# A change to a kernel

A Trainium2 kernel in raw Bass. Each change is traced through the code before it is run; then its result is given, and at the end why.

## The inputs

From the reference program:

~~~python
D_MODEL = 1024
BATCH = 1
SEQ = 256
DEPTH = 2
CHUNK = 64
Q_BLOCK = 128
HEAD_DIM = 64
ROPE_DIM = HEAD_DIM // 4
ROPE_THETA = 500000.0
RMS_EPS = 1e-6
A_HEADS = D_MODEL // (2 * HEAD_DIM)
A_WIDTH = A_HEADS * HEAD_DIM
B_HEADS = D_MODEL // (4 * HEAD_DIM)
B_QK_WIDTH = B_HEADS * 2 * HEAD_DIM
B_VDIM = 2 * HEAD_DIM
B_WIDTH = B_HEADS * B_VDIM
C_WIDTH = D_MODEL // 2
CONV_W = 3
D_HEADS = D_MODEL // (2 * HEAD_DIM)
D_WIDTH = D_HEADS * HEAD_DIM
D_LEFT_CHUNKS = 8
D_BAND = (D_LEFT_CHUNKS + 1) * CHUNK
REL_CLIP = 128
X_HEADS = 4
X_HEAD_DIM = D_MODEL // X_HEADS
N_MEM = 256
D_FF = 2816
N_EVEN = (DEPTH + 1) // 2
N_ODD = DEPTH // 2
EVEN_SIZES = (A_WIDTH, A_WIDTH, A_WIDTH, A_HEADS, B_QK_WIDTH, B_QK_WIDTH, B_WIDTH)
ODD_SIZES = (C_WIDTH, C_WIDTH, C_WIDTH, D_WIDTH, D_WIDTH, D_WIDTH)
EVEN_IN = 3 * A_WIDTH + A_HEADS + 2 * B_QK_WIDTH + B_WIDTH
ODD_IN = 3 * C_WIDTH + 3 * D_WIDTH
EVEN_MIX = A_WIDTH + B_WIDTH
ODD_MIX = C_WIDTH + D_WIDTH
DEPTH_2 = 1
def setup_inputs(seed=0):
    out = dict(first_inputs(seed))
    for name, value in second_inputs(seed + 1).items():
        if name != "x":
            out[name + "_2"] = value
    return out
def setup_inputs(seed=0):
    import zlib
    import numpy as np
    out = dict(_drawn_inputs(seed))
    spreads = {}
    factors = {'odd_qk_gains': 8.0,
     'x_qk_gains': 5.368,
     'norm_mix_2': 8.0,
     'sinks_2': 40.457,
     'lam_re_2': 64.0,
     'lam_im_2': 52.568,
     'log_step_2': 60.296,
     'b_re_2': 64.0,
     'b_im_2': 64.0,
     'c_re_2': 64.0,
     'c_im_2': 64.0,
     'norm_ffn_2': 3.965,
     'norm_final_2': 7.986}
    for name, (base, spread) in spreads.items():
        noise = np.random.default_rng([zlib.crc32(name.encode()), seed]).standard_normal(out[name].shape)
        drawn = base * np.exp(spread * noise) if base else spread * noise
        out[name] = jnp.asarray(drawn.astype(out[name].dtype))
    for name, factor in factors.items():
        out[name] = (out[name] * factor).astype(out[name].dtype)
    return out
~~~

## The kernel

This version passes the check below. Parts that the changes do not touch are left out, as marked.

~~~python
import math
from contextlib import ExitStack
import numpy as np
import concourse.bass as bass
from concourse import mybir
F32 = mybir.dt.float32
F32R = mybir.dt.float32r
I32 = mybir.dt.int32
ALU = mybir.AluOpType
ACT = mybir.ActivationFunctionType
AX = mybir.AxisListType.X
P = 128
# ... lines 13 to 19 left out
NRAW = 5
# ... lines 21 to 57 left out
    def done(self, *items, step=1):
        self.value += step
        for item in items:
            self.now[item] = self.value
        return self.handle, step
    def at(self, item):
        return self.handle, (1 if self.known is None else self.known[item])
# ... lines 65 to 69 left out
    def wait_ge(self, sem, value):
        if self.seen.get(id(sem), 0) < value:
            self.seen[id(sem)] = value
            self.queue.wait_ge(sem, value)
# ... lines 74 to 84 left out
class Kernel:
    def __init__(self, nc, D, ctx, known):
        self.nc, self.D, self.ctx = nc, D, ctx
        self.S = Names()
# ... lines 89 to 92 left out
        S = self.S
        s = self.sems
        (S.dense, S.turned, S.scored, S.mixed, S.driven, S.projected, S.whi, S.xhi, S.squared, S.normed_a, S.silu, S.ahi,
         S.exped, S.copied_a, S.raw_score, S.gate, S.act_own, S.wlo, S.xlo, S.summed, S.rstd, S.normed_d, S.product,
# ... lines 97 to 99 left out
        S.x_in = ((s["x00"], s["x01"]), (s["x10"], s["x11"]))
        S.loaded = tuple(s[f"w{i}"] for i in range(NRAW))
        S.masks, S.cst, S.ln_rows, S.rows, S.sm, S.bl, S.mem, S.rel, S.cl, S.gf, S.cum, S.dec = (
            s[n] for n in ("masks", "cst", "ln_rows", "rows", "sm", "bl", "mem", "rel", "cl", "gf", "cum", "dec"))
        S.alibi = (s["al0"], s["al1"])
        S.keys = {"ka": s["ka"], "km": s["km"]}
        S.spilled = tuple(s[f"sp{i}"] for i in range(4))
        S.tab = (s["tab0"], s["tab1"])
        S.out = (s["out0"], s["out1"])
        self.plan, self.first, self.at, self.place = [], {}, {}, {}
# ... lines 110 to 113 left out
    def memory(self):
# ... lines 115 to 119 left out
        self.hT = [sb(f"hT{i}", [P, 8, 256], F32R) for i in range(2)]
# ... lines 121 to 172 left out
        self.banks = [self.ctx.enter_context(self.nc.psum_tensor(f"b{i}", [P, 512], F32)) for i in range(8)]
# ... lines 174 to 176 left out
    def stat(self, item, n):
        if item not in self.stats:
            self.stats[item] = (self.stat_n, n)
            self.stat_n += n
            assert self.stat_n <= 1600, self.stat_n
        a, n0 = self.stats[item]
        assert n0 == n, item
        return self.st[:, a:a + n]
# ... lines 185 to 194 left out
    def gain(self, i):
        return self.gcol[:, i:i + 1]
# ... lines 197 to 204 left out
def both(T, k0=0):
    return lambda kt, t: tuple(a[:, k0 + kt, t * P:(t + 1) * P] for a in T)
def wide(T, k0=0):
    return lambda kt: tuple(a[:, k0 + kt, :] for a in T)
def flat(T, k0, n):
    return [a[:, k0:k0 + n, :].rearrange("p k t -> p (k t)") for a in T]
class Gemm:
# ... lines 212 to 216 left out
    def cut(self, tiles):
        self.tiles, self.n = tiles, len(tiles)
        self.begin = [sum(tiles[:n]) for n in range(self.n)]
class Ffn:
    def __init__(self, name, g0, l, w_in, w_out, F, gated, scale, before):
        self.name, self.g0, self.l, self.w_in, self.w_out = name, g0, l, w_in, w_out
        self.F, self.gated, self.scale, self.before = F, gated, scale, before
# ... lines 224 to 233 left out
FFNS = (
    Ffn("f0", 0, 0, "ffn1_w_in", "ffn1_w_out", 2816, True, 0.5, None),
# ... lines 236 to 243 left out
BY_ACT = ("kv00", "kv01", "bq", "bk", "aq", "ak")
# ... lines 245 to 251 left out
LAM_INIT = 0.8 - 0.6 * math.exp(-0.3 * 0)
def gemms(K):
    S, G = K.S, {}
    hT, oT, mT = K.hT, K.oT, K.mT
# ... lines 256 to 262 stand in the diff
        add(name, both(hT), 8, ("even_w_in", 0), c0, normed("e"))
    for name, c0 in (("dq", 1536), ("dk", 2048), ("dv", 2560)):
        add(name, both(hT), 8, ("odd_w_in", 0), c0, normed("o"))
    for name, c0 in (("cc", 512), ("ch", 1024), ("cb", 0)):
        add(name, wide(hT), 8, ("odd_w_in", 0), c0, normed("o"), True)
    for l in range(2):
        for c in range(4):
            add(f"kv{l}{c}", both(mT), 8, ("x_w_kv", l), 512 * c, normed(f"m{l}"))
        for c in range(2):
            add(f"xq{l}{c}", both(hT), 8, ("x_w_q", l), 512 * c, normed(f"x{l}"))
            add(f"xo{l}{c}", both(oT), 8, ("x_w_o", l), 512 * c, turned_rows(f"x{l}0", f"x{l}1"))
    for c in range(2):
# ... lines 275 to 279 left out
        add(f"ssm{c}", both(hT, 4), 4, ("w_o_ssm_2", 0), 512 * c, lambda kt: S.alo.at(("o", "ys", kt // 2)))
        add(f"glu{c}", wide(mT), 4, ("w_glu_2", 0), 512 * c, lambda kt: S.alo.at(("o", "zin", kt)), True)
    for name, c0 in (("sqa", 0), ("sqm", 1280), ("su", 768)):
        add(name, wide(hT), 8, ("w_in_2", 0), c0, normed("s"), True)
    for c in range(6):
        add(f"gate{c}", both(hT), 8, ("w_in_2", 0), 2048 + 512 * c, normed("s"))
    for f in FFNS:
        for c in range(f.nch):
            cols = ((256 * c, 256), (f.F + 256 * c, 256)) if f.gated else ((512 * c, 512),)
            G[f"{f.name}up{c}"] = Gemm(f"{f.name}up{c}", both(hT), 8, (f.w_in, f.l), cols, normed(f.name))
# ... lines 290 to 295 left out
def attentions(K):
# ... lines 297 to 299 left out
    def own(name, out_cols, first_out):
        return Attention(name, lambda h, t: qT[rows(h), h // 2, t * P:(t + 1) * P], lambda h, nk: kT[rows(h), h // 2, 0:nk],
                         lambda h, kt: vsb[:, kt, 64 * h:64 * h + 64], out_cols, first_out)
    def shared(name, qd, kd, vd, first_out, sink):
        return Attention(name, lambda h, t: qd[rows(h), h // 2, t * P:(t + 1) * P],
                         lambda h, nk: kd[rows(h), int(h // 4 != h % 2), 0:nk],
                         lambda h, kt: vd[:, kt, 64 * (h // 4):64 * (h // 4) + 64], 0, first_out, sink)
# ... lines 307 to 310 left out
def pe_program(K, G, A):
    S, T = K.S, K.nc.tensor
    pe = Engine(T)
    ident, banks = K.ident, K.banks
    free = [()] * 8
    turn_n, pair_n, pairs = [0], [0], [((0, 2), (1, 3))]
    def open_bank(b):
        for event in free[b]:
            pe.wait_ge(*event)
        free[b] = ()
# ... lines 321 to 339 left out
    def gemm_piece(g, n, pair=None, first=None, last=None):
        first, last = (n == 0 if first is None else first), (n == g.n - 1 if last is None else last)
        k0, nk = g.begin[n], g.tiles[n]
        hi, lo, j = piece(g.W[0], g.W[1], k0, nk, g.cols)
        K.at[g.name, n] = j
# ... lines 345 to 347 left out
        for kk in range(nk):
            kt = k0 + kk
            begins, ends = first and kk == 0, last and kk == nk - 1
            pe.wait_ge(*g.ready(kt))
            if g.turned:
                for m in range(4):
                    cs = slice(P * m, P * m + P)
                    open_bank(pair[m // 2])
                    ins = products(banks[pair[m // 2]][:, 256 * (m % 2):256 * (m % 2) + 256], (hi[:, kk, cs], lo[:, kk, cs]),
                                   g.acts(kt), begins and m % 2 == 0, ends, True)
                    if ends and m == 1:
                        ins.then_inc(*S.dense.done((g.name, 0)))
            else:
                for t in range(2):
                    open_bank(pair[t])
                    ins = products(banks[pair[t]][:, 0:g.width], g.acts(kt, t), (hi[:, kk, :], lo[:, kk, :]), begins, ends)
# ... lines 364 to 366 left out
    def gemm(name, after0, after1, pair=None, beside={}):
# ... lines 368 to 372 left out
        free[K.place[name][0]], free[K.place[name][1]] = (after0,), (after1,)
# ... lines 374 to 377 left out
    def x_ready(stage, t, n):
        return S.x_in[t][n].at(0) if stage is None else S.added.at((stage, t, n))
    def norm_turns(name, before, from_x, groups=range(4)):
        for g in groups:
            b = 6 + g % 2
            open_bank(b)
            for i in range(2):
                for t in range(2):
                    kt = 2 * g + i
                    if from_x:
                        pe.wait_ge(*x_ready(before, t, kt // 4))
                        src = K.x
                    else:
                        pe.wait_ge(*(S.normed_a if t else S.normed_d).at(name))
# ... lines 392 to 398 stand in the diff
        return S.copied_a.at(("raw", name, 0)), S.copied_a.at(("raw", name, 1))
    def head_turn(name, width=512):
        for t in range(2):
            b = turn_bank()
            K.place["h", name, t] = b
            pe.wait_ge(*(S.copied_a.at(("raw", name, t)) if name == "aq" else S.headed.at((name, t, "ready"))))
# ... lines 405 to 407 left out
            free[b] = (head_copied(name, t),)
    def out_turn(name, cols, src, ready, groups=(0, 1)):
        for g in groups:
# ... lines 411 to 418 left out
            free[b] = (S.alo.at(("o", name, g)),)
    def prob_turn(name, i, n):
# ... lines 421 to 431 left out
        free[b] = (S.copied_a.at(("p", name, i)),)
    def probs_ready(name, i):
        pe.wait_ge(*S.copied_a.at(("p", name, i)))
    def score(a, i, ready):
# ... lines 436 to 444 left out
        free[b] = (S.biased.at((a.name, i)),)
    def weigh(a, i, ready):
# ... lines 447 to 452 left out
        for k, h in enumerate(heads):
            for kt in range(nkt):
                ins = T.matmul(banks[7][:, 64 * h:64 * h + 64], K.pT[K.buf(a.name, i)][:, (k * nkt + kt) * P:(k * nkt + kt + 1) * P],
                               a.values(h, kt), start=(kt == 0), stop=(kt == nkt - 1))
        ins.then_inc(*S.mixed.done((a.name, i)))
        if i in (1, 5):
            free[7] = (S.weighed.at((a.name, t)),)
    def ffn(f, extra={}, following=None):
# ... lines 461 to 463 left out
        def turn(c):
            for g in range(f.per // 2):
# ... lines 466 to 476 left out
                free[b] = (S.alo.at((f.name, c, g)),)
# ... lines 478 to 502 left out
        last, groups = f.nch - 1, range(f.per // 2)
# ... lines 504 to 514 left out
        for n in range(2):
            for c in (last - 1, last):
                for g in groups:
# ... lines 518 to 520 left out
                if n == 0 and c == last:
                    for t in range(2):
                        free[2 * t] = (S.added.at((f.name, t, 0)),)
                if n == 1 and c == last - 1 and following:
                    norm_turns(following, f.name, True, (0, 1))
        for t in range(2):
            free[2 * t + 1] = (S.added.at((f.name, t, 1)),)
    def project_x(stage, strips, following, order=(0, 1, 2, 3), beside={}):
        at = 0
        for half in range(2):
            for c in range(2):
                for i in range(2):
# ... lines 533 to 535 left out
                    if (half, c, i) == (1, 1, 0):
                        norm_turns(following, stage, True, (0, 1))
                    at += 1
                if half:
                    pair = K.place[f"{strips}{c}"]
                    for t in range(2):
                        free[pair[t]] = (S.added.at((stage, t, c)),)
    def row_turn():
        pe.wait_ge(*S.ln_rows.at(0))
        T.transpose(banks[4][:, 0:80], K.rows[0:80, :], K.cst[0:80, 0:80]).then_inc(*S.turned.done("rows"))
        free[4] = (S.copied_d.at("gains"),)
# ... lines 547 to 558 left out
        free[b] = (S.trig.at("raw"),)
# ... lines 560 to 585 left out
        free[b] = (S.scan.at("z"),)
# ... lines 587 to 728 left out
    def second():
# ... lines 730 to 738 left out
        free[b] = (S.copied_a.at("spread"),)
        def keys_piece(name, n):
# ... lines 741 to 745 left out
            for kk in range(4):
                kt = 4 * n + kk
                open_bank(pair[0])
                ins = products(banks[pair[0]][:, 0:256], (hi[:, kk, 0:P], lo[:, kk, 0:P]), wide(K.hT)(kt), kt == 0, kt == 7)
                if kt == 7:
                    ins.then_inc(*S.dense.done((name, 0)))
            for kk in range(4):
                kt = 4 * n + kk
                open_bank(pair[1])
                for t in range(2):
                    ins = products(banks[pair[1]][:, P * t:P * t + P], both(K.hT)(kt, t), (hi[:, kk, P:256], lo[:, kk, P:256]),
                                   kt == 0 and t == 0, kt == 7, True)
            ins.then_inc(*S.dense.done(("w", j), *([(name, 1)] if n else [])))
            if n:
                free[pair[0]], free[pair[1]] = (S.copied_d.at((name, 0)),), (S.copied_a.at((name, 1)),)
        def mixed_piece(name, n):
# ... lines 762 to 765 left out
            if n == G[name].n - 1:
                for t in range(2):
                    free[K.place[name][t]] = ((S.gate.at((int(name[4]), t)) if name[:4] == "gate" else
# ... lines 769 to 772 left out
        def outputs_turn(J):
# ... lines 774 to 779 left out
            free[b] = (S.proj.at(J),)
        def drive(k):
# ... lines 782 to 791 left out
            free[b] = (S.back.at(k),)
        def project(k):
# ... lines 794 to 802 left out
            if jj == 3:
                free[6] = (S.scan.at(("z", J)),)
# ... lines 805 to 840 left out
    def mem_turns(l, groups):
        return lambda: norm_turns(f"m{l}", None, False, groups)
    pe.wait_ge(*S.cst.at(0))
    norm_turns("f0", None, True, (0,))
    row_turn()
    norm_turns("f0", None, True, (1,))
# ... lines 847 to 856 left out
def act_program(K, G, A):
    S, E, D = K.S, K.nc.scalar, K.D
    act = Engine(E)
    banks = K.banks
    done = [0]
    def weights(upto):
        while done[0] < min(upto + 1, len(K.plan)):
# ... lines 864 to 869 left out
            E.activation(K.whi[j % NSPLIT][:, 0:n], K.raw[j % NRAW][:, 0:n], ACT.Copy).then_inc(*S.whi.done(j))
# ... lines 871 to 877 left out
    def x_ready(stage, t, n):
        return S.x_in[t][n].at(0) if stage is None else S.added.at((stage, t, n))
# ... lines 880 to 882 left out
            for t in range(2):
                cs = slice(512 * n, 512 * n + 512)
                act.wait_ge(*ready(t, n))
                E.activation(junk[2 * n + t] if junk else K.O[:, t, cs], src[:, t, cs], ACT.Square,
                             accum_out=ss[:, t, n:n + 1]).then_inc(*S.squared.done((name, t, n)))
    def second_row(name, src):
        act.wait_ge(*S.rstd.at((name, 1)))
        E.activation(K.O[:, 1, :], src[:, 1, :], ACT.Copy, scale=K.stat(("y", name), 2)[:, 1:2]).then_inc(*S.normed_a.done(name))
    def turned_halves(name, g0, dst, groups=range(4)):
        for g in groups:
            b = 6 + g % 2
            act.wait_ge(*S.turned.at(("h", name, g)))
            for i in range(2):
                ins = E.activation(dst[0][:, 2 * g + i, :], banks[b][:, 256 * i:256 * i + 256], ACT.Copy, scale=K.gain(g0 + 2 * g + i))
            ins.then_inc(*S.xhi.done(("h", name, g)))
    def out_halves(name, k0, groups=(0, 1), gain=None):
        for g in groups:
            act.wait_ge(*S.turned.at(("o", name, g)))
            E.activation(flat(K.oT, k0 + 2 * g, 2)[0], banks[K.place["o", name, g]][:, :], ACT.Copy,
                         scale=K.gain(gain) if gain else 1.0).then_inc(*S.ahi.done(("o", name, g)))
    def copied(name, *dst):
        for t in range(2):
            act.wait_ge(*S.dense.at((name, t)))
            E.activation(dst[t], banks[K.place[name][t]][:, 0:512], ACT.Copy).then_inc(*S.copied_a.done((name, t)))
    def head_squares(name, rows=None, after=None):
        if after:
            act.wait_ge(*S.summed.at(("heads", after)))
        for t in range(2):
# ... lines 911 to 914 left out
            E.activation(junk, banks[K.place[name][t]][:, 0:512], ACT.Square,
                         scale=K.stat(("y", rows), 2)[:, t:t + 1] if rows else 1.0).then_inc(*S.squared.done((name, t)))
    def raw_copy(name):
        for t in range(2):
            E.activation(K.sqj[t], banks[K.place[name][t]][:, 0:512], ACT.Copy).then_inc(*S.copied_a.done(("raw", name, t)))
    def head_copy(name, dst, k0, gains):
        n = len(gains)
        for t in range(2) if name in BY_ACT else (1,):
            act.wait_ge(*S.turned.at(("head", name, t)))
            src = banks[K.place["h", name, t]][:, 0:512].rearrange("p (k n) -> p k n", k=4)
            for i in range(n):
                ins = E.activation(dst[:, k0 + i:k0 + 4:n, t * P:(t + 1) * P], src[:, i:4:n, :], ACT.Copy, scale=gains[i])
# ... lines 927 to 941 left out
    def probs(name, i):
        act.wait_ge(*S.turned.at(("p", name, i)))
        E.activation(K.pT[K.buf(name, i)], banks[K.place["p", name, i]][:, :], ACT.Copy).then_inc(*S.copied_a.done(("p", name, i)))
    def x_squares(name, before, halves):
        squares(name, K.x, lambda t, n: x_ready(before, t, n), halves)
    def ffn(f, beside={}, extra={}, following=None, gain=0):
        def high(c):
            for g in range(f.per // 2):
                act.wait_ge(*S.turned.at(("a", f.name, c, g)))
                E.activation(flat(K.oT, f.k0(c) + 2 * g, 2)[0], banks[K.place["a", f.name, c, g]][:, :],
                             ACT.Copy).then_inc(*S.ahi.done((f.name, c, g)))
# ... lines 953 to 955 left out
        last, groups = f.nch - 1, f.per // 2
        for c in range(f.nch):
            for p in pieces(f"{f.name}up{c}"):
                if p == 1 and c:
                    high(c - 1)
                if c == 0 and p == 1:
                    turned_halves(f.name, f.g0, K.hT, (2, 3))
# ... lines 963 to 966 left out
            for t in range(2):
# ... lines 968 to 973 left out
                if f.gated:
                    ins = E.activation(s[:, 0:256], bank[:, 0:256], ACT.Silu, scale=rs)
                else:
                    ins = E.activation(s, bank[:, :], ACT.Relu, scale=rs)
# ... lines 978 to 985 left out
        weights(first + 3 * groups - 1 + AHEAD)
        if following:
            turned_halves(following, gain, K.hT, (0, 1))
            x_squares(following, f.name, (0,))
        weights(first + 4 * groups - 1 + AHEAD)
    def project_x(stage, strips, following, gain, order=(0, 1, 2, 3), beside={}):
        at = 0
        for half in range(2):
            for c in range(2):
                for i in range(2):
# ... lines 996 to 998 left out
                    if at == 6:
                        x_squares(following, stage, (0,))
                    at += 1
        turned_halves(following, gain, K.hT, (0, 1))
    def mem_squares(l):
        squares(f"m{l}", K.M, lambda t, n: S.mem.at(l))
    def step_sizes():
        act.wait_ge(*S.trig.at("raw"))
        E.activation(K.SM[:, 0, :], K.stat("raw", 64)[:, 48:64], ACT.Exp).then_inc(*S.act_own.done("dt"))
    def angles():
        act.wait_ge(*S.trig.at("angles"))
        E.activation(K.stat("sin", 32), K.stat("ang", 32), ACT.Sin).then_inc(*S.act_own.done("sin"))
        act.wait_ge(*S.trig.at("shifted"))
        E.activation(K.stat("cos", 32), K.stat("na", 32), ACT.Sin).then_inc(*S.act_own.done("cos"))
        act.wait_ge(*S.trig.at("rate"))
        E.activation(K.SM[:, 1, :], K.stat("w0", 16), ACT.Exp).then_inc(*S.act_own.done("mag"))
    def even():
        act.wait_ge(*S.copied_d.at("all gains"))
        x_squares("e", "f0", (0, 1))
# ... lines 1018 to 1020 left out
        turned_halves("e", 8, K.hT)
# ... lines 1022 to 1024 left out
        for p in pieces("bk"):
            if p == 0:
                head_copy("kv00", K.xkT, 0, [K.gain(114), K.gain(115)])
# ... lines 1028 to 1031 left out
        for p in pieces("bv"):
            if p == 0:
                head_squares("bk", None, "bq")
                head_copy("bq", K.qT[:, 4:8, :], 0, [K.gain(125)])
        strip("af", 2)
        na, l2 = K.M[0:8, 1, 768:1024], K.stat("lam", 2)
        def decays():
            act.wait_ge(*S.trig.at("lam"))
            E.activation(l2, l2, ACT.Exp).then_inc(*S.act_own.done("lam"))
            act.wait_ge(*S.scan.at("na"))
            E.activation(na, na, ACT.Exp).then_inc(*S.act_own.done("exp"))
            act.wait_ge(*S.act_own.latest())
            E.activation(na, na, ACT.Ln, bias=1.0).then_inc(*S.act_own.done("ln"))
# ... lines 1045 to 1048 left out
        def diff_square(t, last):
            act.wait_ge(*S.mixed.at(("eB", last)))
            E.activation(K.O[:, t, 512:1024], banks[7][:, :], ACT.Copy).then_inc(*S.act_own.done())
            E.activation(K.Sb[3] if t else K.pT[3], banks[7][:, :], ACT.Square).then_inc(*S.squared.done(("eB", t)))
        def query_sums(t):
# ... lines 1054 to 1058 left out
            ins.then_inc(*S.act_own.done(("bias", t)))
# ... lines 1060 to 1116 left out
    def cross(l):
# ... lines 1118 to 1126 left out
        def raw_scores(i):
            act.wait_ge(*S.scored.at((X, i)))
            E.activation(K.Sb[i % 4], banks[K.place["s", X, i]][:, :], ACT.Copy, scale=0.0625).then_inc(*S.raw_score.done((X, i)))
# ... lines 1130 to 1153 left out
    def odd():
# ... lines 1155 to 1158 left out
        turned_halves("o", 48, K.hT)
# ... lines 1160 to 1162 left out
        for p in pieces("dk"):
            if p == 0:
                head_copy("kv10", K.xkT, 0, [K.gain(118), K.gain(119)])
                head_squares("dq")
        for p in pieces("dv"):
            if p == 0:
                head_copy("dq", K.qT, 0, [K.gain(122)])
# ... lines 1170 to 1173 left out
        for p in pieces("cc"):
            if p == 0:
                head_copy("dk", K.kT, 0, [K.gain(123)])
# ... lines 1177 to 1194 left out
        for p in pieces("kv11"):
            if p == 0:
                probs("oA", 3)
                for m in range(2):
                    act.wait_ge(*S.conv.at(("o", m)))
                    E.activation(flat(K.oT, 2 * m, 2)[0], rows(4 + 2 * m), ACT.Copy).then_inc(*S.ahi.done(("o", "oc", m)))
# ... lines 1201 to 1210 left out
        head_copy("kv11", K.xkT, 4, [K.gain(118), K.gain(119)])
# ... lines 1212 to 1215 left out
    def second():
        rs = K.stat(("y", "s"), 2)
        for p in pieces("su"):
            if p == 0:
                x_squares("s", "f3", (1,))
                turned_halves("s", 80, K.hT, (2, 3))
        act.wait_ge(*S.turned.at("spread"))
        E.activation(K.spread, banks[K.place["spread"]][:, 0:256], ACT.Copy).then_inc(*S.copied_a.done("spread"))
        def values(name, i):
            act.wait_ge(*S.dense.at((name, 1)))
            for t in range(2):
                ins = E.activation(K.kT[:, 4 + i, P * t:P * t + P], banks[K.place[name][1]][:, P * t:P * t + P], ACT.Copy,
                                   scale=rs[:, t:t + 1])
            ins.then_inc(*S.copied_a.done((name, 1)))
        def gate(c, opened=False):
            for t in range(2):
# ... lines 1232 to 1234 left out
                E.activation(K.gates[c // 2][:, t, 512 * (c % 2):512 * (c % 2) + 512], banks[K.place[f"gate{c}"][t]][:, :],
                             ACT.Sigmoid if opened else ACT.Copy,
                             scale=rs[:, t:t + 1]).then_inc(*S.gate.done((c, t), *([(c, t, "open")] if opened else [])))
# ... lines 1238 to 1244 left out
        for s, (name, n) in enumerate(MIXED):
# ... lines 1246 to 1266 left out
            if s in ZIN_AT:
                for J in ZIN_AT[s]:
                    act.wait_ge(*S.scan.at(("z", J)))
                    E.activation(zin[:, J, :], zin[:, J, :], ACT.Gelu_apprx_tanh).then_inc(*S.act_own.done(("gelu", J)))
                for J in ZIN_AT[s]:
                    act.wait_ge(*S.act_own.at(("gelu", J)))
                    E.activation(K.mT[0][:, J, :], zin[:, J, :], ACT.Copy).then_inc(*S.ahi.done(("o", "zin", J)))
# ... lines 1274 to 1277 left out
        E.activation(K.stat("warm", 2)[:, 1:2], K.stat("warm", 2)[:, 0:1], ACT.Sigmoid).then_inc(*S.act_own.done())
# ... lines 1279 to 1284 left out
        for m in range(2):
            act.wait_ge(*S.product.at(("glu", m)))
            E.activation(flat(K.hT, 4 + 2 * m, 2)[0], K.qT[:, 4 + 2 * m:6 + 2 * m, :].rearrange("p a b -> p (a b)"),
                         ACT.Copy).then_inc(*S.ahi.done(("o", "ys", m)))
# ... lines 1289 to 1303 left out
        for a in range(2):
            E.dma_start(K.rows[120:122, 64 * a:64 * a + 64], D["even_qk_gains"][0, 0:2]).then_inc(*S.rows.done(0, step=16))
            E.dma_start(K.rows[122:124, 64 * a:64 * a + 64], D["odd_qk_gains"][0]).then_inc(*S.rows.done(0, step=16))
            E.dma_start(K.rows[125:127, 64 * a:64 * a + 64], D["even_qk_gains"][0, 2:4]).then_inc(*S.rows.done(0, step=16))
    def mem_halves(l, groups):
# ... lines 1309 to 1315 stand in the diff
    turned_halves("f0", 0, K.hT, (1,))
    weights(1)
    ffn(FFNS[0], {(0, 2): lambda: x_squares("f0", None, (0,)), (2, 1): step_sizes, (3, 0): angles}, {
        4: lambda: mem_squares(0), 6: lambda: second_row("m0", K.M), 7: mem_halves(0, (0, 1)), 8: mem_halves(0, (2, 3))})
    even()
    cross(0)
    ffn(FFNS[1], {}, {2: lambda: mem_squares(1), 4: lambda: second_row("m1", K.M), 5: mem_halves(1, (0, 1)), 6: mem_halves(1, (2, 3))},
        "f2", 40)
# ... lines 1324 to 1331 left out
    for n in range(2):
        act.wait_ge(*S.final.at((0, n)))
        cs = slice(512 * n, 512 * n + 512)
        E.activation(K.O[:, 0, cs], K.O[:, 0, cs], ACT.Copy, scale=K.stat(("y", "end"), 2)[:, 0:1]).then_inc(*S.normed_a.done(("end", n)))
        act.wait_ge(*S.normed_a.at(("end", n)))
        E.dma_start(D["out"].rearrange("b (t p) d -> t p (b d)", p=P)[0][:, cs], K.O[:, 0, cs]).then_inc(*S.out[0].done(n, step=16))
def dve_program(K, G, A):
    S, V = K.S, K.nc.vector
    dve = Engine(V)
    banks = K.banks
    done = [0]
    def weights(upto):
        while done[0] < min(upto + 1, len(K.plan)):
# ... lines 1345 to 1348 left out
            V.tensor_tensor(K.wlo[j % NSPLIT][:, 0:n], K.raw[j % NRAW][:, 0:n], K.whi[j % NSPLIT][:, 0:n].bitcast(F32),
                            ALU.subtract).then_inc(*S.wlo.done(j))
# ... lines 1351 to 1397 left out
            before()
            for t in range(2):
                V.scalar_tensor_tensor(out=y[:, t:t + 1], in0=u[:, t:t + 1], scalar=1.5, in1=y[:, t:t + 1], op0=ALU.add,
                                       op1=ALU.mult).then_inc(*(S.rstd.done((name, t)) if k == 2 else S.dve_own.done()))
    def first_row(name, src):
# ... lines 1403 to 1417 stand in the diff
        V.tensor_tensor(lo, src, hi.bitcast(F32), ALU.subtract).then_inc(*S.alo.done(key))
    def out_lows(name, k0, groups=(0, 1), gain=None):
        for g in groups:
            if gain:
                hi, lo = flat(K.oT, k0 + 2 * g, 2)
                dve.wait_ge(*S.ahi.at(("o", name, g)))
                V.scalar_tensor_tensor(out=lo, in0=banks[K.place["o", name, g]][:, :], scalar=K.gain(gain), in1=hi.bitcast(F32),
                                       op0=ALU.mult, op1=ALU.subtract).then_inc(*S.alo.done(("o", name, g)))
# ... lines 1426 to 1443 left out
    def head_scale(name, nh, hd, roped=False, pair=None, after=None):
        rs = K.stat(("rs", pair), 4 * nh)[:, 2 * nh:4 * nh] if pair else K.stat(("rs", name), 2 * nh)
        before()
        if after:
            dve.wait_ge(*S.turned.at(("head", after, 1)))
        for t in range(2):
            V.tensor_tensor(K.sqj[t].rearrange("p (h d) -> p h d", h=nh),
                            banks[K.place[name][t]][:, 0:512].rearrange("p (h d) -> p h d", h=nh),
                            rs[:, t * nh:t * nh + nh].unsqueeze(2).to_broadcast([P, nh, hd]),
                            ALU.mult).then_inc(*S.headed.done((name, t), *(() if roped else ((name, t, "ready"),))))
    def head_rope(name, gi):
        for t in range(2):
# ... lines 1456 to 1465 left out
            V.tensor_tensor(x1, K.rtmp[:, 0, :, :], K.rtmp[:, 1, :, :], ALU.subtract).then_inc(*S.dve_own.done())
            V.tensor_tensor(x2, K.rtmp[:, 2, :, :], K.rtmp[:, 3, :, :], ALU.add).then_inc(*S.headed.done((name, t, "ready")))
    def head_beside(name, nh, hd, other, rows=None):
        for p in pieces(other):
# ... lines 1470 to 1473 left out
            elif p == 2:
                head_scale(name, nh, hd)
    def head_copy(name, dst, k0, gains):
# ... lines 1477 to 1479 left out
        for i in range(n):
            out, part = dst[:, k0 + i:k0 + 4:n, 0:P], src[:, i:4:n, :]
# ... lines 1482 to 1491 left out
        V.scalar_tensor_tensor(out=s3, in0=banks[K.place["s", name, i]][:, 0:nh * nk].rearrange("p (h k) -> p h k", h=nh),
                               scalar=scales[:, t:t + 1] if scales is not None else 0.125, in1=bias(hs, t), op0=ALU.mult,
                               op1=ALU.add).then_inc(*S.biased.done((name, i)))
# ... lines 1495 to 1523 left out
    def added(stage, t, n, bank, scale, ready):
        cs = slice(512 * n, 512 * n + 512)
        dve.wait_ge(*ready)
        V.scalar_tensor_tensor(out=K.x[:, t, cs], in0=banks[bank][:, :], scalar=scale, in1=K.x[:, t, cs], op0=ALU.mult,
                               op1=ALU.add).then_inc(*S.added.done((stage, t, n)))
    def project_x(stage, strips, following, gain, order=(0, 1, 2, 3), beside={}):
        at = 0
        for half in range(2):
            for c in range(2):
                for i in range(2):
                    if at == 6:
                        for t in range(2):
                            added(stage, t, 0, K.place[f"{strips}0"][t], 1.0, S.dense.at((f"{strips}0", t)))
# ... lines 1537 to 1540 left out
        turned_lows(following, gain, K.hT, (0, 1))
        for t in range(2):
            added(stage, t, 1, K.place[f"{strips}1"][t], 1.0, S.dense.at((f"{strips}1", t)))
    def ffn(f, beside={}, extra={}, following=None, gain=0, after=None):
# ... lines 1545 to 1549 left out
                weights(K.first[f.name, "row", chunk, rows[-1]] + AHEAD)
        last, groups = f.nch - 1, f.per // 2
        for c in range(f.nch):
            for p in pieces(f"{f.name}up{c}"):
                if p == 1 and c:
# ... lines 1555 to 1561 stand in the diff
            for t in range(2):
                bank, s, a = banks[K.place[f"{f.name}up{c}"][t]], K.fs[(2 * c + t) % 4], K.fa[(2 * c + t) % 4]
                dve.wait_ge(*S.silu.at((f.name, c, t)))
                if f.gated:
                    ins = V.scalar_tensor_tensor(out=a[:, 0:256], in0=bank[:, 256:512], scalar=K.stat(("y", f.name), 2)[:, t:t + 1],
# ... lines 1567 to 1577 left out
        for n in range(2):
            if n == 0:
                weights(first + 2 * groups - 1 + AHEAD)
            else:
                weights(first + 2 * groups + AHEAD)
                if following:
                    turned_lows(following, gain, K.hT, (0, 1))
                weights(first + 4 * groups - 1 + AHEAD)
            for t in range(2):
                added(f.name, t, n, 2 * t + n, f.scale, S.dense.at((f.name, t, n)))
# ... lines 1588 to 1600 left out
    def trig_rows():
# ... lines 1602 to 1605 left out
        bank = banks[K.place["trig"]]
# ... lines 1607 to 1609 left out
        V.tensor_scalar(K.gain(124), K.gain(124), 1.0 - LAM_INIT, None, ALU.mult).then_inc(*S.dve_own.done())
        for i in (120, 125):
            V.tensor_scalar(K.gain(i), K.gain(i), 0.125, None, ALU.mult).then_inc(*S.dve_own.done())
# ... lines 1613 to 1619 left out
    def trig_turns():
# ... lines 1621 to 1624 left out
        dve.wait_ge(*S.act_own.at("dt"))
# ... lines 1626 to 1629 left out
        V.tensor_scalar(k, k, MAGIC, None, ALU.subtract).then_inc(*S.dve_own.done())
# ... lines 1631 to 1633 left out
        V.tensor_scalar(kh, kh, MAGIC, 2048.0, ALU.subtract, ALU.mult).then_inc(*S.dve_own.done())
        before()
        V.tensor_tensor(kl, k, kh, ALU.subtract).then_inc(*S.dve_own.done())
# ... lines 1637 to 1651 left out
    def trig_tables():
        dve.wait_ge(*S.act_own.at("sin"))
        dve.wait_ge(*S.act_own.at("cos"))
# ... lines 1655 to 1663 left out
        dve.wait_ge(*S.act_own.at("mag"))
# ... lines 1665 to 1675 left out
    def trig_factors():
# ... lines 1677 to 1686 left out
        V.tensor_tensor(w[4], w[4], w[5], ALU.subtract).then_inc(*S.dve_own.done())
        before()
        V.tensor_tensor(SM[:, 5, :], w[4], w[2], ALU.mult).then_inc(*S.dve_own.done())
    def input_matrices():
# ... lines 1691 to 1700 left out
        V.tensor_tensor(B0, tA, tB, ALU.subtract).then_inc(*S.bt.done(("rows", 0)))
# ... lines 1702 to 1711 left out
    def lambda_value():
        l2, nl = K.stat("lam", 2), K.stat("nl", 1)
        dve.wait_ge(*S.act_own.at("lam"))
        V.tensor_tensor(nl, l2[:, 1:2], l2[:, 0:1], ALU.subtract).then_inc(*S.dve_own.done())
        before()
        V.tensor_scalar(nl, nl, -LAM_INIT, None, ALU.add).then_inc(*S.dve_own.done())
    def even():
# ... lines 1719 to 1723 left out
        turned_lows("e", 8, K.hT)
# ... lines 1725 to 1731 left out
        for p in pieces("bv"):
# ... lines 1733 to 1736 left out
            elif p == 2:
                head_scale("bk", 8, 64, True, "b", "bq")
# ... lines 1739 to 1746 left out
        V.scalar_tensor_tensor(out=nz, in0=z, scalar=-1.0, in1=z, op0=ALU.mult, op1=ALU.min).then_inc(*S.scan.done("na"))
        V.tensor_scalar(z, z, 0.0, None, ALU.min).then_inc(*S.dve_own.done())
        for p in pieces("aq"):
            if p == 1:
                dve.wait_ge(*S.act_own.at("ln"))
                before()
                V.tensor_tensor(z, z, nz, ALU.subtract).then_inc(*S.dve_own.done())
# ... lines 1754 to 1759 left out
        def item(i):
# ... lines 1761 to 1764 left out
            dve.wait_ge(*S.act_own.at(("bias", t)))
# ... lines 1766 to 1822 left out
        for p in pieces("ak"):
            if p == 0:
                diff_scores(0)
                head_sums("aq", 8, 64, "a", 0)
# ... lines 1827 to 1831 left out
                diff_scores(1)
        for p in pieces("av"):
            if p == 0:
                head_sums("ak", 8, 64, "a", 1)
                blend(1)
# ... lines 1837 to 1845 stand in the diff
                diff_sums(0)
            elif p == 2:
                item(1)
                diff_sums(1)
                diff_weighed()
        for p in pieces("kv02"):
# ... lines 1852 to 1857 left out
            elif p == 2:
# ... lines 1859 to 1861 left out
                head_scale("kv01", 2, 256, False, None, "ak")
# ... lines 1863 to 1867 left out
    def cross(l):
        X, q0, q1, v = f"x{l}", f"xq{l}0", f"xq{l}1", f"kv{l}3"
        gains = [K.gain(112 + 4 * l), K.gain(113 + 4 * l)]
        for p in pieces(q0):
            if p == 0:
                turned_lows(X, (5 * l + 2) * 8, K.hT, (2, 3))
# ... lines 1874 to 1891 left out
        for p in pieces(v):
# ... lines 1893 to 1899 left out
            elif p == 2:
                head_scale(q1, 2, 256)
# ... lines 1902 to 1911 left out
    def odd():
# ... lines 1913 to 1916 left out
        turned_lows("o", 48, K.hT)
# ... lines 1918 to 1921 left out
        for p in pieces("dq"):
# ... lines 1923 to 1926 left out
            elif p == 2:
                head_scale("kv10", 2, 256)
                rel_bias(0)
        for p in pieces("dk"):
            if p == 0:
                rel_bias(1)
                head_copy("kv10", K.xkT, 0, [K.gain(118), K.gain(119)])
# ... lines 1934 to 1936 left out
            elif p == 2:
                head_scale("dq", 8, 64)
                rel_bias(2)
        for p in pieces("dv"):
            if p == 0:
                rel_bias(3)
                head_copy("dq", K.qT, 0, [K.gain(122)])
# ... lines 1944 to 1946 left out
            elif p == 2:
                head_scale("dk", 8, 64)
# ... lines 1949 to 1959 left out
        def tap(i):
            for c in range(4):
                y, u, w = uc[:, 4 + c, i:256], uc[:, c, 0:256 - i], K.gain(96 + 4 * (2 - i) + c)
# ... lines 1963 to 1967 left out
        for p in pieces("cc"):
            if p == 0:
                head_copy("dk", K.kT, 0, [K.gain(123)])
# ... lines 1971 to 1997 left out
        for p in pieces("kv12"):
# ... lines 1999 to 2003 left out
            elif p == 2:
                head_scale("kv11", 2, 256)
            elif p == 3:
                weighed("oA", 1)
        head_copy("kv11", K.xkT, 4, [K.gain(118), K.gain(119)])
        project_x("o", "oo", "x1", 56, (0, 1, 2, 3), {0: lambda: out_lows("oA", 4)})
    def second():
        for p in pieces("su"):
            if p == 0:
                turned_lows("s", 80, K.hT, (2, 3))
# ... lines 2014 to 2047 left out
        def outputs(J):
# ... lines 2049 to 2051 left out
            for ri in range(2):
                dst = bass.AP(buf.tensor, buf.offset + 512 * ri, [[4096, P], [160, 4], [1, 32]])
                ins = V.tensor_scalar(dst, b[:, P * ri:P * ri + P].rearrange("p (j c) -> p j c", j=4),
# ... lines 2055 to 2080 left out
        def state_out(J):
            dve.wait_ge(*S.projected.at(4 * J + 3))
            V.scalar_tensor_tensor(out=zin[:, J, :], in0=K.uT[:, J, :], scalar=K.gain(108 + J), in1=banks[6][:, 0:256],
# ... lines 2084 to 2087 left out
        for s, (name, n) in enumerate(MIXED):
# ... lines 2089 to 2117 left out
            for J in ZIN_AT.get(s - 1, ()):
                dve.wait_ge(*S.ahi.at(("o", "zin", J)))
                V.tensor_tensor(K.mT[1][:, J, :], zin[:, J, :], K.mT[0][:, J, :].bitcast(F32), ALU.subtract).then_inc(*S.alo.done(("o", "zin", J)))
# ... lines 2121 to 2128 left out
        for m in range(2):
            dve.wait_ge(*S.product.at(("glu", m)))
            low_halves(K.hT, 4 + 2 * m, pair_of(K.qT, 4 + 2 * m), ("o", "ys", m))
# ... lines 2132 to 2149 left out
    def end():
        row_rstd("end")
        dve.wait_ge(*S.rstd.at(("end", 1)))
        for n in range(2):
            cs = slice(512 * n, 512 * n + 512)
            dve.wait_ge(*S.final.at((1, n)))
# ... lines 2156 to 2163 stand in the diff
    ffn(FFNS[0], {(2, 2): trig_turns, (2, 3): trig_angles, (3, 1): trig_tables, (3, 2): trig_factors, (3, 3): input_matrices},
        {1: trig_rows, 3: input_copies, 5: lambda: mem_rows(0), 7: mem_lows(0, (0, 1)), 8: mem_lows(0, (2, 3))})
    even()
    cross(0)
    ffn(FFNS[1], {}, {3: lambda: mem_rows(1), 5: mem_lows(1, (0, 1)), 6: mem_lows(1, (2, 3))}, "f2", 40)
# ... lines 2169 to 2175 left out
def pool_program(K, G, A):
    S, E, D = K.S, K.nc.gpsimd, K.D
# ... lines 2178 to 2198 left out
    def phase_table(J):
# ... lines 2200 to 2206 left out
        while n < 256:
# ... lines 2208 to 2210 left out
            for out, (a, b), op in ((0, (cw, sw), ALU.subtract), (1, (sw, cw), ALU.add)):
# ... lines 2212 to 2229 left out
    def decay_rows(t, heads):
        pool.wait_ge(*S.dec.at(0))
        hs, ks = slice(heads[0], heads[-1] + 1), slice(P * t, P * t + P)
        dst = K.biasA[:, hs, ks] if t else K.biasB[:, hs, ks]
        E.tensor_tensor(dst, K.biasA[:, hs, ks], K.maskc[:, P:256].unsqueeze(1).to_broadcast([P, len(heads), P]),
                        ALU.add).then_inc(*S.decayed.done(t))
    def second_loads():
        for i, dst in enumerate((K.biasA, K.biasB)):
# ... lines 2238 to 2241 left out
            E.dma_start(dst[:, :, :], D["alibi"][i]).then_inc(*S.alibi[i].done(0, step=16))
# ... lines 2243 to 2252 left out
    def swapped_keys(name, dst):
        pool.wait_ge(*S.copied_d.at((name, 0)))
        for a in range(2):
            E.dma_start(dst[64 * (1 - a):64 * (1 - a) + 64, 1, :], dst[64 * a:64 * a + 64, 0, :]).then_inc(*S.keys[name].done(0, step=16))
    def turn_back(k):
# ... lines 2258 to 2262 left out
        E.tensor_tensor(X[:, 1, :], T[:, 0, 1, :], T[:, 1, 0, :], ALU.subtract).then_inc(*S.turned_back.done(k))
    def turn_forth(k):
# ... lines 2265 to 2268 left out
        E.tensor_tensor(X[:, 0, :], T[:, 0, 0, :], T[:, 1, 1, :], ALU.subtract).then_inc(*S.pool_own.done())
        E.tensor_tensor(X[:, 1, :], T[:, 0, 1, :], T[:, 1, 0, :], ALU.add).then_inc(*S.turned_forth.done(k))
    E.memset(K.stat("warm", 2), 0.0).then_inc(*S.zeroed.done("warm"))
# ... lines 2272 to 2305 left out
def sp_program(K, G, A):
    S, Q, D = K.S, K.nc.sync, K.D
# ... lines 2308 to 2314 left out
    for j, (name, l, k0, nk, cols) in enumerate(K.plan):
        width = sum(w for _, w in cols)
        dst = K.raw[j % NRAW][:, 0:nk * width].rearrange("p (k n) -> p k n", k=nk)
# ... lines 2318 to 2320 left out
        for c0, w in cols:
            Q.dma_start(dst[:, :, off:off + w], D[name][l, k0 * P:(k0 + nk) * P, c0:c0 + w].rearrange("(k p) n -> p k n", p=P)
# ... lines 2323 to 2338 left out
        K = Kernel(nc, D, ctx, known)
# ... lines 2340 to 2377 left out
~~~

## The check

Each version is built for the chip and then run in the instruction-level simulator with its race detector on. The run must end, and the outputs must be finite and agree with the reference within bounds. A version can fail by a data race, a semaphore race, a deadlock, NaN or inf, wrong values, a read of memory that it has not written, or a refusal by the build. The simulator fills memory that was never written with NaN and refuses most reads of bytes that still belong to an earlier tile. The race detector takes semaphore waits and drains, with what follows from them, as order. Queue order serves between TensorE's matmuls and transposes, except in the row-tile case below; on another engine it does not order a compute instruction's write after an earlier compute instruction's read, whatever the distance. It also counts as data races, when nothing orders them, two engines on one PSUM bank and 32-partition quadrant, reads included; two matmuls from different row tiles of one tiling mode into one bank and quadrant; and two Pool instructions in which different Q7 cores both read or both write the same 16 partitions, the cores being counted from each operand's start partition. A wait on an engine's compute instruction covers its earlier compute instructions. Most reads of SBUF or PSUM bytes last written under another tensor's name are refused, padding included.

## Change 1, to the kernel above

~~~diff
--- before.py
+++ after.py
@@ -256,7 +256,7 @@
     def add(name, acts, KT, W, c0, ready, turned=False):
         G[name] = Gemm(name, acts, KT, W, ((c0, 512),), ready, turned)
     def normed(stage):
-        return lambda kt: S.xlo.at(("h", stage, kt // 2))
+        return lambda kt: S.xlo.at(("h", stage, kt // 2, kt % 2))
     def turned_rows(*halves):
         return lambda kt: S.alo.at(("o", halves[kt // 4], kt % 4 // 2))
     for name, c0 in (("aq", 0), ("ak", 512), ("av", 1024), ("bq", 1544), ("bk", 2056), ("bv", 2568)):
@@ -392,7 +392,7 @@
                         src = K.O
                     ins = T.transpose(banks[b][:, (2 * i + t) * P:(2 * i + t + 1) * P], src[:, t, kt * P:(kt + 1) * P], ident)
             ins.then_inc(*S.turned.done(("h", name, g)))
-            free[b] = (S.xlo.at(("h", name, g)),)
+            free[b] = (S.xlo.at(("h", name, g, 1)),)
     def head_copied(name, t):
         return (S.copied_a if t or name in BY_ACT else S.copied_d).at(("head", name, t))
     def raw_copied(name):
@@ -1309,7 +1309,7 @@
         return lambda: turned_halves(f"m{l}", (5 * l + 3) * 8, K.mT, groups)
     row_loads()
     act.wait_ge(*S.zeroed.at("warm"))
-    E.activation(K.stat("warm", 2)[:, 1:2], K.stat("warm", 2)[:, 0:1], ACT.Copy).then_inc(*S.act_own.done())
+    E.activation(K.stat("warm", 2)[:, 1:2], K.stat("warm", 2)[:, 0:1], ACT.Silu).then_inc(*S.act_own.done())
     act.wait_ge(*S.copied_d.at("gains"))
     turned_halves("f0", 0, K.hT, (0,))
     weights(0)
@@ -1403,15 +1403,14 @@
         dve.wait_ge(*S.rstd.latest())
         V.tensor_scalar(K.O[:, 0, :], src[:, 0, :], K.stat(("y", name), 2)[:, 0:1], None,
                         ALU.mult).then_inc(*S.normed_d.done(name))
-    def turned_lows(name, g0, dst, groups=range(4)):
+    def turned_lows(name, g0, dst, groups=range(4), tiles=(0, 1)):
         for g in groups:
             b = 6 + g % 2
             dve.wait_ge(*S.xhi.at(("h", name, g)))
-            for i in range(2):
-                ins = V.scalar_tensor_tensor(out=dst[1][:, 2 * g + i, :], in0=banks[b][:, 256 * i:256 * i + 256],
-                                             scalar=K.gain(g0 + 2 * g + i), in1=dst[0][:, 2 * g + i, :].bitcast(F32),
-                                             op0=ALU.mult, op1=ALU.subtract)
-            ins.then_inc(*S.xlo.done(("h", name, g)))
+            for i in tiles:
+                V.scalar_tensor_tensor(out=dst[1][:, 2 * g + i, :], in0=banks[b][:, 256 * i:256 * i + 256],
+                                       scalar=K.gain(g0 + 2 * g + i), in1=dst[0][:, 2 * g + i, :].bitcast(F32),
+                                       op0=ALU.mult, op1=ALU.subtract).then_inc(*S.xlo.done(("h", name, g, i)))
     def low_halves(T, k0, src, key):
         hi, lo = flat(T, k0, 2)
         dve.wait_ge(*S.ahi.at(key))
@@ -1555,7 +1554,7 @@
                     low(c - 1)
                 if c == 0 and p == 1:
                     turned_lows(f.name, f.g0, K.hT, (2, 3))
-                if c == 0 and p == (2 if f.before else 4):
+                if c == 0 and p == (2 if f.before else 3):
                     row_rstd(f.name)
                 if (c, p) in beside:
                     beside[c, p]()
@@ -1837,9 +1836,9 @@
             elif p == 1:
                 diff_scores(2)
                 head_rstd("a", 16, 64, None, "ak")
+                head_scale("ak", 8, 64, False, "a", "aq")
             elif p == 2:
                 blend(2)
-                head_scale("ak", 8, 64, False, "a", "aq")
         for p in pieces("kv01"):
             if p == 1:
                 item(0)
@@ -2156,8 +2155,9 @@
             V.tensor_scalar(K.O[:, 1, cs], K.O[:, 1, cs], K.stat(("y", "end"), 2)[:, 1:2], None,
                             ALU.mult).then_inc(*S.normed_d.done(("end", n)))
     preamble()
-    turned_lows("f0", 0, K.hT, (0,))
+    turned_lows("f0", 0, K.hT, (0,), (0,))
     weights(0)
+    turned_lows("f0", 0, K.hT, (0,), (1,))
     def mem_lows(l, groups):
         return lambda: turned_lows(f"m{l}", (5 * l + 3) * 8, K.mT, groups)
     turned_lows("f0", 0, K.hT, (1,))
~~~

### Trace

1. The hunks in order.
 - `normed`: the wait key on `S.xlo` gains `kt % 2`.
 - `norm_turns`: `free[b]` for banks 6 and 7 waits on the key ending in 1.
 - ACT preamble: the warm-up activation on `K.stat("warm", 2)` becomes Silu.
 - `turned_lows`: a `tiles` argument; each of the two instructions increments `S.xlo` under its own key. It touches banks 6/7, `dst[0]`, `dst[1]`.
 - DVE `ffn`: `row_rstd` for a stage without `before` moves from piece 4 to piece 3.
 - DVE `even`, pieces of `av`: `head_scale("ak", ...)` moves from piece 2, after `blend(2)`, to piece 1, after `head_rstd`. It touches `K.sqj`, ak's banks, `S.headed`.
 - DVE tail: group 0 of f0 is split around `weights(0)`.

2. Keys of `S.xlo`. The writer gives `("h", name, g, i)` with 2g+i the tile. The reader asks `("h", stage, kt // 2, kt % 2)`. kt=0 gives (0,0), kt=1 gives (0,1), kt=5 gives (2,1), kt=7 gives (3,1). Each matches `dst[1][:, 2 * g + i, :]` with 2g+i = kt. Every printed caller except the f0 group 0 pair uses both tiles, and that pair supplies 0 and then 1, so all eight keys exist once per stage. No printed reader keeps the three-part key. A reader in an omitted line cannot be examined.

3. Values of `S.xlo`. `done` adds 1 and stores the value, and `then_inc` carries the step. For f0: group 0 gives 1 and 2, group 1 gives 3 and 4, group 2 gives 5 and 6, group 3 gives 7 and 8. All increments come from one in-order engine, so value v can be reached only when its own instruction and the earlier ones are complete. `wait_ge` skips a wait only when an equal or larger value has been seen. No second engine increments it, so no wait can be met by a different set of increments.

4. Does matmul kt read more than tile kt? `both` returns `a[:, k0 + kt, t * P:(t + 1) * P]` and `wide` returns `a[:, k0 + kt, :]`, with k0 = 0 wherever `normed` is used. At kt=0 PE reads tile 0 of `hT[0]` and `hT[1]`. The high tile was written by ACT before `S.xhi.done(("h", name, g))`, for which DVE waits before the low instruction, so the wait on value 1 reaches ACT's write as well. While PE multiplies tile 0, DVE may write low tile 1, which has other bytes, and read high tile 1. The `glu` and `ssm` strips carry their own `S.alo` waits. That closes the finer wait for both layouts.

5. `keys_piece` has no per-tile wait in its printed loop and reads `wide(K.hT)(kt)`. Is it exposed? Its events come from omitted lines 741 to 745 and from the `su` strip before it. A full `su` strip waits kt=7, which is the last xlo of stage s, so a later PE read is covered if `su` leads, as the ACT and DVE sides of `second` both have it. The changed granularity does not weaken the kt=7 wait.

6. Banks 6 and 7. `norm_turns` for group 2 opens bank 6 by waiting for `(h, name, 0, 1)`. Tile 1's low is issued after tile 0's low in every case, so this value covers both DVE reads; ACT's reads end before `S.xhi`, which DVE awaited. Could PE's early kt=0 matmul collide with DVE still reading bank 6 for tile 1? An ffn's early kt=0 matmul writes banks 4 and 5, and the initial pairs for the other strips are `((0, 2), (1, 3))`; the transposes use `6 + g % 2`. Different banks, and any reuse of 6 passes `open_bank`. No conflict.

7. Reuse of hT by the next stage. ACT's `turned_halves` waits on `S.turned`, signalled by a PE transpose. The skill page on TensorE states that matmuls start and complete in program order, so matmuls queued before that transpose have finished reading the old tiles. DVE's write follows through xhi. The finer events remove none of this.

8. The split of group 0 in the DVE tail. The order is low tile 0 (waits xhi of group 0), then `weights(0)` (needs whi 0), then low tile 1, then group 1. Can this lock? ACT runs `turned_halves` (0,), `weights(0)`, group 1; whi 0 depends on the first load and not on xlo. PE's group 1 goes to bank 7 and needs no xlo. So `weights(0)` finishes and value 2 follows. The two low tiles are independent of each other on DVE. Closed.

9. Silu warm-up. It reads column 0, memset to 0.0 by Pool and awaited by `S.zeroed.at("warm")`, and writes column 1. Silu of 0 is 0, and Silu is used in the ffn already with an SBUF output. The later Sigmoid does the same with this pair. Legal and finite.

10. `row_rstd("f0")` at piece 3. It needs the squares of both halves. ACT squares half 0 at (0, 2); half 1 is in omitted lines. Suspicion: can DVE block at piece 3 on a square that ACT issues only at piece 4, behind a weight conversion that needs DVE? If the usual lookahead holds, DVE has produced lows to 3 + AHEAD, and ACT's conversion 4 + AHEAD needs the PE to free the split slot of an earlier j, at most 3 + AHEAD; raw buffer 4 + AHEAD needs the lows of five pieces earlier. Both are already issued. The activations for those pieces came from `turned_lows(..., (2, 3))` at piece 1. So a one-piece difference is no cycle; a larger one is not visible. The consumer, the silu after the strip, still comes later.

11. `head_scale("ak")` at piece 1. It reads `rs` [16:32] of `("rs", "a")`, written by `head_rstd` just before. Does `before()` cover that writer with no `blend(2)` between? In `head_beside`, piece 2 calls `head_scale` with no printed DVE work of that kind in front of it, so the passing pattern does not lean on a blend; the body of `before` and the end of `head_rstd` are omitted. The `sqj` overwrite is guarded: `dve.wait_ge(*S.turned.at(("head", after, 1)))` with after = "aq" waits for PE's second transpose of the aq copies, which also covers the first. The ACT raw copies precede those transposes. ak's banks were complete before `head_sums("ak", ...)` at piece 0.

12. Can that wait lock? PE's `head_turn("aq")` needs only `S.copied_a.at(("raw", "aq", t))` and its turn bank. The lock would arise if PE placed it behind work that needs a later DVE instruction, for example a transpose that needs `blend(2)`. PE's `even` order is omitted. The raw copies follow strip aq and are one strip old by av, and bq's analogous head copy is consumed by ACT at piece 0 of the strip after bk, which suggests the turn lies within the next strip. No cycle is shown. `S.headed` increments keep one producer, so waits for ak follow their new values.

13. Weighing. Keys, values, tile bytes and bank releases close on printed lines. The riskiest new access is `head_scale("ak")` writing `K.sqj` a piece earlier, closed by the wait on `("head", "aq", 1)`; a deadlock through unseen PE order is the leftover risk. The forecast is a pass.

Verdict before the run: it passes the check (chance of passing: 83 in 100).

### Result

The version passed the check. It also gave the right result on a Trainium2 chip.

## Why change 1 passed

A near version failed with a data race:

~~~text
PsumBankConflict: PSUM bank conflict (core 0): DVE READ(b6) and the earlier Activation READ(b6) both use PSUM bank 6, partitions 0-31, and nothing orders them: the earlier instruction is Activation instruction #17 and engine DVE is only synchronized with Activation instructions through #15.
Prior Instruction I-9016 : ACT Activation out=[dt.float32r@hT0_set+256:[[2048, 128], [1, 256]]] in=[dt.float32@b6_set+256:[[512, 128], [1, 256]], 0, dt.float32@gcol_set+1:[[127, 128], [1, 1]], 0] func=ActivationFunctionType.Copy  update:S[s_xhi]++1
[cut]
~~~

From that version to this one:

~~~diff
--- before.py
+++ after.py
@@ -889,11 +889,11 @@
         act.wait_ge(*S.rstd.at((name, 1)))
         E.activation(K.O[:, 1, :], src[:, 1, :], ACT.Copy, scale=K.stat(("y", name), 2)[:, 1:2]).then_inc(*S.normed_a.done(name))
-    def turned_halves(name, g0, dst, groups=range(4), tiles=(0, 1)):
+    def turned_halves(name, g0, dst, groups=range(4)):
         for g in groups:
             b = 6 + g % 2
             act.wait_ge(*S.turned.at(("h", name, g)))
-            for i in tiles:
-                E.activation(dst[0][:, 2 * g + i, :], banks[b][:, 256 * i:256 * i + 256], ACT.Copy,
-                             scale=K.gain(g0 + 2 * g + i)).then_inc(*S.xhi.done(("h", name, g, i)))
+            for i in range(2):
+                ins = E.activation(dst[0][:, 2 * g + i, :], banks[b][:, 256 * i:256 * i + 256], ACT.Copy, scale=K.gain(g0 + 2 * g + i))
+            ins.then_inc(*S.xhi.done(("h", name, g)))
     def out_halves(name, k0, groups=(0, 1), gain=None):
         for g in groups:
@@ -1312,7 +1312,6 @@
     E.activation(K.stat("warm", 2)[:, 1:2], K.stat("warm", 2)[:, 0:1], ACT.Silu).then_inc(*S.act_own.done())
     act.wait_ge(*S.copied_d.at("gains"))
-    turned_halves("f0", 0, K.hT, (0,), (0,))
+    turned_halves("f0", 0, K.hT, (0,))
     weights(0)
-    turned_halves("f0", 0, K.hT, (0,), (1,))
     turned_halves("f0", 0, K.hT, (1,))
     weights(1)
@@ -1408,6 +1407,6 @@
         for g in groups:
             b = 6 + g % 2
+            dve.wait_ge(*S.xhi.at(("h", name, g)))
             for i in tiles:
-                dve.wait_ge(*S.xhi.at(("h", name, g, i)))
                 V.scalar_tensor_tensor(out=dst[1][:, 2 * g + i, :], in0=banks[b][:, 256 * i:256 * i + 256],
                                        scalar=K.gain(g0 + 2 * g + i), in1=dst[0][:, 2 * g + i, :].bitcast(F32),
~~~

The easiest break is on banks 6 and 7, where ACT makes the high half and DVE the low half of the same transposed tiles. The check counts two engines reading one bank and quadrant as a race when nothing orders them. The change makes DVE's `S.xlo` finer but leaves `S.xhi` per group: `turned_halves` increments only after its second activation, and `dve.wait_ge(*S.xhi.at(("h", name, g)))` precedes the `for i in tiles` loop. So both ACT reads of the bank end before DVE's first. ACT's next read of bank 6 follows PE's transposes for group 2, which wait for `S.xlo.at(("h", name, g, 1))` of group 0; that covers both DVE reads.

The near version incremented `S.xhi` after each activation and moved DVE's wait inside the loop. Its message names an Activation with output `hT0_set+256`, input `b6_set+256` and scale `gcol_set+1`: tile 1 of group 0. DVE was synchronized through #15, likely tile 0's activation, and its read of b6 was likely tile 0's low half, unordered with #17.

The deciding rule is in the check, the message and the PSUM page, where reads against reads collide too. Splitting DVE's tiles around `weights(0)` is harmless because ACT has already left the bank.

The trace in hindsight. The forecast was right. Step 6 decided it, with "ACT's reads end before `S.xhi`, which DVE awaited"; step 4 gives the same order for the SBUF tile. The last step ranked the `head_scale` move as riskier, while the near failure lies on the bank that step 6 closed.



Recounted: xlo values 1 to 8 for f0, and the `rs` slice [16:32] for nh = 8, both hold. Steps 5, 10, 11 and 12 rested partly on left-out lines: PE's order around `su`, the lookahead bodies, `before()` and `head_rstd`, and where PE turns aq. The pass settles those doubts for this program: no deadlock and no race. The chip result was also right.

To carry over. When a handshake between two engines that read one PSUM bank is made finer, check whether the first engine still has reads of that bank to issue after its signal. Splitting the last reader's signal is safe if the bank's release waits for its last piece.
